# A change to a kernel

A Trainium2 kernel in Tile. Each change is traced through the code before it is run; then its result is given, and at the end why.

## The inputs

From the reference program:

~~~python
D_MODEL = 1024
BATCH = 1
SEQ = 256
DEPTH = 1
DEC_BATCH = 1
DEC_SEQ = 32
PAST_LEN = 256
CHUNK = 64
A_HEADS = 4
A_HEAD_DIM = 256
A_WIDTH = A_HEADS * A_HEAD_DIM
B_HEADS = 8
B_HEAD_DIM = 128
B_WIDTH = B_HEADS * B_HEAD_DIM
IDX_HEADS = 8
IDX_DIM = 64
TOPK_MAX = 256
Q_BLOCK = 16
N_BUCKETS = 32
MAX_DISTANCE = 128
LN_EPS = 1e-5
HEAD_NORM_EPS = 1e-6
DN_ALPHA = (2 * DEPTH) ** 0.25
DN_BETA = (8 * DEPTH) ** -0.25
COL_SIZES = (A_WIDTH, A_WIDTH, A_WIDTH, A_WIDTH, A_WIDTH, A_HEADS, A_HEADS,
             B_WIDTH, B_WIDTH, B_WIDTH, B_WIDTH, IDX_HEADS * IDX_DIM, IDX_DIM, IDX_HEADS,
             D_MODEL, D_MODEL)
IN_COLS = sum(COL_SIZES)
kernel_name = 'hybrid_mlstm_dsa_stream_step'
_drawn_inputs = setup_inputs
def setup_inputs(seed: int = 0) -> dict:
    key = jax.random.key(seed)
    ks = jax.random.split(key, 20)
    nrm = lambda i, shape: jax.random.normal(ks[i], shape, jnp.float32)
    return {
        'x_prompt': nrm(0, (BATCH, SEQ, D_MODEL)),
        'x_sample': nrm(1, (DEC_BATCH, DEC_SEQ, D_MODEL)),
        'cache_k': nrm(2, (DEC_BATCH, PAST_LEN, B_HEADS, B_HEAD_DIM)),
        'cache_v': nrm(3, (DEC_BATCH, PAST_LEN, B_HEADS, B_HEAD_DIM)),
        'cache_idx_k': nrm(4, (DEC_BATCH, PAST_LEN, IDX_DIM)),
        'state_C': nrm(5, (DEC_BATCH, A_HEADS, A_HEAD_DIM, A_HEAD_DIM)) * 0.1,
        'state_n': nrm(6, (DEC_BATCH, A_HEADS, A_HEAD_DIM)) * 0.5,
        'state_m': nrm(7, (DEC_BATCH, A_HEADS)),
        'w_in': nrm(8, (D_MODEL, IN_COLS)) * (D_MODEL ** -0.5),
        'b_gates': jnp.concatenate([0.1 * nrm(9, (A_HEADS,)),
                                    jnp.linspace(3.0, 6.0, A_HEADS, dtype=jnp.float32) + 0.01 * nrm(10, (A_HEADS,))]),
        'a_norm_g': 1.0 + 0.01 * nrm(11, (A_WIDTH,)),
        'w_out_a': nrm(12, (A_WIDTH, D_MODEL)) * (A_WIDTH ** -0.5) * DN_BETA,
        'w_out_b': nrm(13, (B_WIDTH, D_MODEL)) * (B_WIDTH ** -0.5) * DN_BETA,
        'w_o': nrm(14, (D_MODEL, D_MODEL)) * (D_MODEL ** -0.5) * DN_BETA,
        'rel_bias': 0.2 * nrm(15, (N_BUCKETS, B_HEADS)),
        'ln_g': 1.0 + 0.01 * nrm(16, (D_MODEL,)),
        'ln_b': 0.01 * nrm(17, (D_MODEL,)),
    }
def setup_inputs(seed=0):
    import zlib
    import numpy as np
    out = dict(_drawn_inputs(seed))
    spreads = {}
    factors = {'cache_k': 4.35,
     'cache_v': 3.473,
     'cache_idx_k': 3.929,
     'a_norm_g': 8.0,
     'w_out_b': 2.891,
     'rel_bias': 8.0,
     'ln_g': 5.714,
     'ln_b': 5.743}
    for name, (base, spread) in spreads.items():
        noise = np.random.default_rng([zlib.crc32(name.encode()), seed]).standard_normal(out[name].shape)
        drawn = base * np.exp(spread * noise) if base else spread * noise
        out[name] = __import__('jax').numpy.asarray(drawn.astype(out[name].dtype))
    for name, factor in factors.items():
        out[name] = (out[name] * factor).astype(out[name].dtype)
    return out
~~~

## The kernel

This version passes the check below. Parts that the changes do not touch are left out, as marked.

~~~python
from collections import defaultdict
from contextlib import ExitStack
import numpy as np
import concourse.bass as bass
import concourse.tile as tile
from concourse import mybir
from concourse._compat import with_exitstack
F32 = mybir.dt.float32
F32R = mybir.dt.float32r
BF = mybir.dt.bfloat16
AF = mybir.ActivationFunctionType
OP = mybir.AluOpType
AX = mybir.AxisListType
PSUM = bass.MemoryType.PSUM
DRAM = bass.MemoryType.DRAM
D = 1024
TP = 256
TS = 32
T = TP + TS
KT = D // 128
AH, AD = 4, 256
BH, BD = 8, 128
IH, ID = 8, 64
CHUNK = 64
WARM = 18
MID = 4
FIRST = 5
LEAD = T + 128 * FIRST
CALM = 8
PAST = 256
ALPHA = 2.0 ** 0.25
LN_EPS = 1e-5
HEAD_EPS = 1e-6
NREL = 416
REL0 = 287
RUNS = (8, 12, 16, 23, 32, 46, 64, 91)
MASK = -1e30
NOT_ADMISSIBLE = -3.0e38
TAKEN = -3.39e38
TAKEN_LIMIT = -3.2e38
SIZES = [("qa", 1024), ("ka", 1024), ("va", 1024), ("oa", 1024), ("za", 1024), ("ia", 4), ("fa", 4),
         ("qb", 1024), ("kb", 1024), ("vb", 1024), ("zb", 1024), ("qi", 512), ("ki", 64), ("wi", 8),
         ("ga", 1024), ("gb", 1024)]
START = {}
_o = 0
for _n, _s in SIZES:
    START[_n] = _o
    _o += _s
def tile_order():
    order = [("sm", 0)] + [("qi", j) for j in range(4)]
    for h in range(BH):
        order += [("qb", h), ("kb", h)]
    order += [("vb", k) for k in range(KT)]
    for h in range(AH):
        for n in ("qa", "ka"):
            order += [(n, 2 * h), (n, 2 * h + 1)]
    order += [("va", k) for k in range(KT)]
    order += [("zb", j) for j in range(8)]
    for h in range(AH):
        for j in (2 * h, 2 * h + 1):
            order += [("oa", j), ("za", j)]
    for j in range(8):
        order += [("gb", j), ("wb", j)]
    for j in range(8):
        order += [("ga", j), ("wa", j)]
    order += [("wo", k) for k in range(KT)]
    return order
ORDER = tile_order()
NT = len(ORDER)
POS = {t: i for i, t in enumerate(ORDER)}
def ap_of(t, offset, dims):
    return bass.AP(tensor=t.tensor, offset=t.offset + offset, ap=dims)
@with_exitstack
def body(ctx, tc, a, o):
    nc = tc.nc
    pe, act, dve, pool, sp = nc.tensor, nc.scalar, nc.vector, nc.gpsimd, nc.sync
    P = ctx.enter_context(tc.tile_pool(name="keep", bufs=1))
    ps = ctx.enter_context(tc.tile_pool(name="ps", bufs=1, space=PSUM))
    dr = ctx.enter_context(tc.tile_pool(name="dr", bufs=1, space=DRAM))
    ctx.enter_context(tc.manual_schedule())
    def sb(name, shape, dt=F32, tag=None, bufs=1):
        return P.tile(shape, dt, name=name, tag=tag or name, bufs=bufs)
    def bank(name, n=512):
        return ps.tile([128, 512], F32, name=name, tag="side", bufs=6)
    jobs = defaultdict(list)
    procs = []
    def at(slot, fn, *args):
        jobs[slot].append((fn, args))
    def start(slot, gen):
        at(slot, procs.append, gen)
    store, lazy = {}, {}
    stage = {}
    split = {}
    high = set()
    loaded = set()
    def load_tile(t):
        if t >= NT or t in loaded:
            return
        loaded.add(t)
        stage[t] = sb(f"wst{t}", [128, KT * 128], tag="wst", bufs=8)
        sp.dma_start(stage[t], a["w"][:, t - FIRST])
    def pair(name):
        return (sb(f"wh{name}", [128, KT * 128], F32R, tag="wh", bufs=4),
                sb(f"wl{name}", [128, KT * 128], F32R, tag="wl", bufs=4))
    def split_hi(t):
        if t >= NT or t in high:
            return
        load_tile(t)
        split[t] = pair(t)
        act.copy(split[t][0], stage[t])
        high.add(t)
    def split_lo(t):
        if t >= NT:
            return
        wh, wl = split[t]
        dve.tensor_tensor(wl, stage[t], wh.bitcast(F32), OP.subtract)
    xh = sb("xh", [128, KT, T], F32R)
    xl = sb("xl", [128, KT, T], F32R)
    warm = sb("warm", [128, 256], BF)
    dve.memset(warm, 0.0)
    wp = bank("warm_p")
    def keep_warm(n):
        for _ in range(n):
            pe.matmul(wp[:, :256], lhsT=warm[:, :128], rhs=warm, start=True, stop=True)
    keep_warm(WARM)
    early = sb("early", [128, 2064], tag="v1l")
    bms = early[:, 512:1088].rearrange("p (g t) -> p g t", g=2)
    kiT = early[:, 1088:1376]
    cki = early[:, 1376:1632]
    early2 = sb("early2", [8, NREL + 40], tag="vaT")
    rtab, rbt = early2[:, 0:NREL], early2[:, NREL:]
    lead = [sb(f"wst_k{k}", [128, KT * 128], tag="wst", bufs=8) for k in range(KT)]
    cut = T + 128
    sp.dma_start(lead[0][:, 0:cut], a["first"][:, 0, 0:cut])
    act.dma_start(lead[0][:, cut:LEAD], a["first"][:, 0, cut:])
    for k in range(1, KT):
        sp.dma_start(lead[k][:, 0:LEAD], a["first"][:, k])
    leads = []
    for k in range(KT):
# ... lines 140 to 145 left out
        if k == 0:
            dve.tensor_tensor(wl[:, 0:128], raw[:, T:cut], wh[:, 0:128].bitcast(F32), OP.subtract)
        p = cut if k == 0 else T
        act.copy(wh[:, p - T:LEAD - T], raw[:, p:LEAD])
        dve.tensor_tensor(wl[:, p - T:LEAD - T], raw[:, p:LEAD], wh[:, p - T:LEAD - T].bitcast(F32), OP.subtract)
# ... lines 151 to 156 left out
    load_tile(FIRST + 3)
    ident, smask = cst[:, 0:128], cst[:, 128:160]
    sp.dma_start(rbt, a["rel_bias"])
    load_tile(FIRST + 4)
    for c in range(2):
        sp.dma_start(cki[64 * c:64 * c + 64], a["cache_idx_k"])
    ang = sb("ang", [128, 8])
    at(40, lambda: sp.dma_start(ang, a["a_norm_g"]))
    def bias_table():
        r = rtab
        row = dr.tile([8, 384], F32, name="rrow")
        rows = dr.tile([8, 320], F32, name="rrows")
        scr = dr.tile([128, 8, 384], F32, name="rscr")
        scs = dr.tile([TS, 8, 320], F32, name="rscs")
        pool.tensor_copy(r[:, REL0 - 7:REL0 + 1], rbt[:, 32:40])
        pool.tensor_copy(r[:, REL0 + 1:REL0 + 8], rbt[:, 17:24])
        for i, n in enumerate(RUNS):
            end = RUNS[i + 1] if i < 7 else 288
            pool.tensor_copy(r[:, REL0 - end + 1:REL0 - n + 1], rbt[:, 8 + i:9 + i].to_broadcast([8, end - n]))
            end = min(end, 129)
            pool.tensor_copy(r[:, REL0 + n:REL0 + end], rbt[:, 24 + i:25 + i].to_broadcast([8, end - n]))
            if i == 3:
                yield
        yield
        sp.dma_start(row, r[:, REL0 - 255:REL0 + 129])
        sp.dma_start(rows, r[:, 0:320])
        yield
        yield
        for c in range(0, 128, 64):
            sp.dma_start(scr[c:c + 64], ap_of(row, 0, [[0, 64], [1, 8 * 384]]))
            yield
        sp.dma_start(scs, ap_of(rows, 0, [[0, TS], [1, 8 * 320]]))
        yield
        yield
# ... lines 191 to 199 left out
        yield
        pool.tensor_copy(bm[:, :, 256:384], bm[:, :, 128:256])
    start(8, bias_table())
    wn = sb("wn", [128, 8])
    wp0 = sb("wp0", [128, 4])
    ws = sb("ws", [128, 2])
    gnat = sb("gnat", [128, 2, 3, 4])
    gns = sb("gns", [128, 3])
    wms = sb("wms", [128, TS])
# ... lines 209 to 211 left out
    def evac_small(p):
        sm = early[:, 1632:1920]
        store["sm"] = sm
        act.copy(sm, p[:, :T])
        at(cur[0] + 1, small_parts)
    def small_parts():
        sm = store["sm"]
# ... lines 219 to 225 left out
        store["ig"], store["z"] = ig, z
        act.activation(ig, sm[64:68], AF.Identity, bias=small[:, 0:1])
        dve.tensor_scalar(z, sm[96:100], small[:, 1:2], None, op0=OP.add)
        start(cur[0] + 1, gates())
        procs.append(index_weights())
        at(cur[0] + 3, lambda: sp.dma_start(o["idx_k"], kiT[0:64]))
    def index_weights():
        rows = dr.tile([8, T], F32, name="rwi")
        sp.dma_start(rows, store["sm"][68:76])
        yield
        sp.dma_start(wn, ap_of(rows, 128, [[1, 128], [T, 8], [1, 1]]))
        for e in range(2):
            sp.dma_start(wp0[64 * e:64 * e + 64], ap_of(rows, e * T + 64, [[1, 64], [2 * T, 4], [1, 1]]))
        yield
        for i in range(4):
            sp.dma_start(ws[32 * i:32 * i + 32], ap_of(rows, 2 * i * T + TP, [[1, TS], [T, 2], [1, 1]]))
        c8 = float(np.float32(IH ** -0.5))
        for w in (wn, wp0):
# ... lines 244 to 246 left out
    def gates():
# ... lines 248 to 281 left out
        g, emn, wst, u, tail = (gt[:, i] for i in (0, 1, 2, 3, 5))
# ... lines 283 to 291 left out
        act.activation(emn, m, AF.Exp, scale=-1.0)
# ... lines 293 to 297 left out
        rows = dr.tile([6, 4, T], F32, name="rgate")
# ... lines 299 to 329 left out
    def evac_qi(j, p):
        act.copy(qis[:, j], p[:, TP:T])
        half = (slice(0, 64), slice(64, 128))
        parts = [(e, slice(t0, t1), slice(c, c + t1 - t0))
                 for e, t0, t1, c in ((0, 64, 128, 128), (0, 128, 256, 0), (1, 64, 256, 192))]
        for e, new, c in parts:
            act.copy(qst[half[e], j, c], p[half[e], new])
        for e, new, c in parts:
            own, other = half[e], half[1 - e]
            dve.tensor_tensor(qst[other, j, c], p[own, new], qst[own, j, c].bitcast(F32), OP.subtract)
# ... lines 340 to 342 left out
        srel = [sb(f"srel{i}", [128, T], tag="ba", bufs=2) for i in range(2)]
# ... lines 344 to 420 left out
    def load_cache_k():
        lazy["ckT"] = sb("ckT", [128, 8, PAST], tag="a4")
        sp.dma_start(lazy["ckT"], a["cache_k"])
    at(18, load_cache_k)
    at(22, lambda: sp.dma_start(cv, a["cache_v"]))
    scale = float(np.float32(BD ** -0.5))
    def two_parts(name, src, hi_tag, lo_tag, bufs=1):
        hi, lo = (sb(f"{name}{n}", list(src.shape), F32R, tag=t, bufs=bufs) for n, t in (("h", hi_tag), ("l", lo_tag)))
        act.copy(hi, src)
        dve.tensor_tensor(lo, src, hi.bitcast(F32), OP.subtract)
        return hi, lo
    def three(out, lh, ll, rh, rl, first=True, last=True):
        pe.matmul(out, lhsT=lh, rhs=rh, start=first, stop=False)
        pe.matmul(out, lhsT=lh, rhs=rl, start=False, stop=False)
        pe.matmul(out, lhsT=ll, rhs=rh, start=False, stop=last)
    def sample_logits():
        two = range(2)
        lazy["as"] = q = [bank(f"as{g}") for g in two]
        for c, keys in ((slice(0, 256), lazy["ckT"]), (slice(256, T), kbT[:, :, TP:T])):
            for g in two:
                for i in range(4):
                    h = 4 * g + i
                    pe.matmul(q[g][32 * i:32 * i + 32, c], lhsT=qbT[:, h, TP:T], rhs=keys[:, h], start=True, stop=True)
    def attn_sample():
        while "masked" not in store:
            yield
        two = range(2)
        q = lazy["as"]
        lgs = []
        for g in two:
            lg = sb(f"lgs{g}", [128, 384], tag="lg", bufs=3)[:, :T]
            lgs.append(lg)
            st = sb(f"sts{g}", [128, 4], tag="st", bufs=3)
            dve.scalar_tensor_tensor(lg, q[g][:, :T], scale, bms[:, g], op0=OP.mult, op1=OP.add)
            dve.tensor_reduce(st[:, 0:1], lg, axis=AX.X, op=OP.max, negate=True)
            act.activation(lg, lg, AF.Exp, bias=st[:, 0:1], accum_out=st[:, 2:3])
            dve.reciprocal(st[:, 1:2], st[:, 2:3])
            dve.tensor_scalar(lg, lg, st[:, 1:2], None, op0=OP.mult)
        pts = [sb(f"pst{g}", [128, 384], tag="kw", bufs=2) for g in two]
        for g in two:
            dve.memset(pts[g][:, 256:384], 0.0)
        yield
        yield
        p = [bank(f"aspt{g}") for g in two]
        for g in two:
            for b in two:
                pe.transpose(p[g][:, 128 * b:128 * b + 128], lgs[g][:, 128 * b:128 * b + 128], ident)
        for g in two:
            pe.transpose(p[g][:TS, 256:384], lgs[g][:, 256:T], ident)
        for g in two:
            act.copy(pts[g][:, 0:256], p[g][:, 0:256])
            for i in range(4):
                r = slice(32 * i, 32 * i + 32)
                act.copy(pts[g][r, 256 + 32 * i:288 + 32 * i], p[g][:TS, 256 + 32 * i:288 + 32 * i])
        yield
        q = [bank(f"os{g}") for g in two]
        for g in two:
            for b in range(3):
                for i in range(4):
                    c = slice(128 * (4 * g + i), 128 * (4 * g + i) + 128)
                    pe.matmul(q[g][32 * i:32 * i + 32, 0:128],
                              lhsT=pts[g][:, 128 * b + 32 * i:128 * b + 32 * i + 32],
                              rhs=cv[:, b, c] if b < 2 else vs[:, g], start=(b == 0), stop=(b == 2))
        on = [sb(f"on{g}", [128, 128], tag="ba", bufs=2) for g in two]
        for g in two:
            act.copy(on[g], q[g][:, 0:128])
        yield
        p = bank("ost")
        for g in two:
            pe.transpose(p[:, 128 * g:128 * g + 128], on[g], ident)
        act.copy(obT[:, :, TP:T], p[:, 0:256].rearrange("p (h t) -> p h t", h=8))
    def attn(h):
        while "masked" not in store:
            yield
        bm = store["bm"]
        qh, ql = two_parts(f"q{h}", qbT[:, h, 128:256], "qph", "qpl")
        kh, kl = two_parts(f"k{h}", kbT[:, h, 0:256], "kph", "kpl")
        yield
        q = bank(f"al{h}")
        pe.matmul(q[:, 256:384], lhsT=qbT[:, h, 0:128], rhs=kbT[:, h, 0:128], start=True, stop=True)
        three(q[:, 0:256], qh, ql, kh, kl)
        lg = sb(f"lg{h}", [128, 384], tag="lg", bufs=3)
        st = sb(f"st{h}", [128, 8], tag="st", bufs=3)
        dve.scalar_tensor_tensor(lg, q[:, :384], scale, bm[:, h], op0=OP.mult, op1=OP.add)
        parts = (slice(0, 256), slice(256, 384))
        for i, s in enumerate(parts):
            dve.tensor_reduce(st[:, i:i + 1], lg[:, s], axis=AX.X, op=OP.max, negate=True)
# ... lines 508 to 515 left out
        vh, vl = two_parts(f"v{h}", vn[:, 0, 128 * h:128 * h + 128], "vph", "vpl")
        p = bank(f"apt{h}")
        for i, c in enumerate((256, 0, 128)):
            pe.transpose(p[:, 128 * i:128 * i + 128], lg[:, c:c + 128], ident)
        pt = sb(f"pt{h}", [128, 128], tag="sw", bufs=2)
        ph, pl = (sb(f"pt{n}{h}", [128, 256], F32R, tag="hn", bufs=2) for n in "hl")
        act.copy(ph, p[:, 0:256])
        act.copy(pt, p[:, 256:384])
        dve.tensor_tensor(pl, p[:, 0:256], ph.bitcast(F32), OP.subtract)
        yield
        c = slice(128 * h, 128 * h + 128)
        q = bank(f"av{h}")
        three(q[:, 0:256], vh, vl, ph, pl, last=False)
        pe.matmul(q[:, 128:256], lhsT=vn[:, 1, c], rhs=pt, start=False, stop=True)
        act.copy(obT[:, h, 0:TP], q[:, 0:TP])
    qaT = sb("qaT", [128, 8, T], tag="a3")
    kaT = sb("kaT", [128, 8, T])
    def load_states():
        lazy["stC"] = sb("stC", [128, 4, 2, 257])
        sp.dma_start(lazy["stC"], a["state_C"])
    def load_state():
        lazy["v1h"] = sb("v1h", [128, AH, 2, 258], F32R, tag="cv")
        lazy["v1l"] = sb("v1l", [128, AH, 2, 258], F32R, tag="v1l")
        pool.memset(lazy["v1h"][:, :, :, 256:258].bitcast(F32), 1.0)
        pool.memset(lazy["v1l"][:, :, :, 256:258].bitcast(F32), 0.0)
    at(POS["zb", 7], load_state)
    at(POS["qa", 6], load_states)
    def mlstm(h):
        d = slice(2 * h, 2 * h + 2)
        qh, ql = two_parts(f"qa{h}", qaT[:, d, 0:256], "kw", "kw", 2)
        kh, kl = two_parts(f"ka{h}", kaT[:, d, 0:128], "kph", "kpl")
        yield
        yield
        GT = lazy["GT"]
        s = bank(f"s{h}")
        for kd in range(2):
            three(s[:, 0:256], kh[:, kd], kl[:, kd], qh[:, kd], ql[:, kd], kd == 0, kd == 1)
        for kd in range(2):
            pe.matmul(s[:, 256:384], lhsT=kaT[:, 2 * h + kd, 128:256], rhs=qaT[:, 2 * h + kd, 128:256],
                      start=(kd == 0), stop=(kd == 1))
        sw = sb(f"sw{h}", [128, 384], tag="sw", bufs=2)
        dve.tensor_tensor(sw, s[:, 0:384], wmat[:, h], OP.mult)
        yield
        swh = sb(f"swh{h}", [128, 384], F32R, tag="lg", bufs=3)
        swl = sb(f"swl{h}", [128, 384], F32R, tag="lg", bufs=3)
        act.copy(swh, sw)
        dve.tensor_tensor(swl, sw, swh.bitcast(F32), OP.subtract)
        v1h, v1l = lazy["v1h"][:, h], lazy["v1l"][:, h]
        v = lazy["va"][:, :, 256 * h:256 * h + 256]
        act.copy(v1h[:, :, 0:256], v)
        dve.tensor_tensor(v1l[:, :, 0:256], v, v1h[:, :, 0:256].bitcast(F32), OP.subtract)
        yield
        yield
        num = [bank(f"n{h}{b}") for b in range(2)]
        for lb, c, sb_ in ((0, 0, 0), (1, 128, 0), (1, 256, 1)):
            first, last = sb_ == 0, sb_ == lb
            c = slice(c, c + 128)
            pe.matmul(num[lb][:, :258], lhsT=swh[:, c], rhs=v1h[:, sb_], start=first, stop=False)
            pe.matmul(num[lb][:, :258], lhsT=swh[:, c], rhs=v1l[:, sb_], start=False, stop=False)
            pe.matmul(num[lb][:, :258], lhsT=swl[:, c], rhs=v1h[:, sb_], start=False, stop=last)
        hn = yield from head_norm(h, num, gnat[:, :, 1, h], tag="hn", bufs=2)
        yield
        while "state_done" not in store or cur[0] <= POS["za", 2 * h + 1] + 1:
            yield
        bah, bal = branch_a()
        ba = []
        for vb in range(2):
            p = bank(f"ht{h}{vb}")
            c = slice(128 * vb, 128 * vb + 128)
            for b in range(2):
                pe.transpose(p[:, 128 * b:128 * b + 128], hn[:, b, c], ident)
            ba.append(sb(f"ba{h}{vb}", [128, TP], tag="ba", bufs=2))
            dve.tensor_tensor(ba[vb], p[:, :TP], GT[:, 2 * h + vb, :TP], OP.mult)
        yield
        for vb in range(2):
            j = 2 * h + vb
            act.copy(bah[:, j, :TP], ba[vb])
            dve.tensor_tensor(bal[:, j, :TP], ba[vb], bah[:, j, :TP].bitcast(F32), OP.subtract)
    def k_weighted(h):
        if h == 0:
            lazy["kwh"] = sb("kwh", [128, AH, 2, 256], F32R, tag="a1")
            lazy["kwl"] = sb("kwl", [128, AH, 2, 256], F32R, tag="a3")
        kwh, kwl = lazy["kwh"][:, h], lazy["kwl"][:, h]
        p = bank(f"kt{h}")
        for kd in range(2):
            for b in range(2):
                pe.transpose(p[:, 256 * b + 128 * kd:256 * b + 128 * kd + 128],
                             kaT[:, 2 * h + kd, 128 * b:128 * b + 128], ident)
        for b in range(2):
            k = slice(256 * b, 256 * b + 256)
            act.activation(kwh[:, b], p[:, k], AF.Identity, scale=gnat[:, b, 2, h:h + 1])
            dve.scalar_tensor_tensor(kwl[:, b], p[:, k], gnat[:, b, 2, h:h + 1], kwh[:, b].bitcast(F32),
                                     op0=OP.mult, op1=OP.subtract)
    def state_prompt(h):
        kwh, kwl, v1h, v1l = (lazy[n][:, h] for n in ("kwh", "kwl", "v1h", "v1l"))
        if h == 0:
            lazy["oc"] = sb("oc_all", [128, AH, 2, 257], tag="a6")
        oc = lazy["oc"][:, h]
        for kd in range(2):
            p = ps.tile([128, 512], F32, name=f"c{h}{kd}", tag="proj", bufs=2)
            k = slice(128 * kd, 128 * kd + 128)
            for b in range(2):
                pe.matmul(p[:, :258], lhsT=kwh[:, b, k], rhs=v1h[:, b], start=(b == 0), stop=False)
                pe.matmul(p[:, :258], lhsT=kwh[:, b, k], rhs=v1l[:, b], start=False, stop=False)
                pe.matmul(p[:, :258], lhsT=kwl[:, b, k], rhs=v1h[:, b], start=False, stop=(b == 1))
            act.copy(oc[:, kd], p[:, :257])
            if h == AH - 1:
                act.dma_start(o["C_prompt"][:, h, kd:kd + 1], oc[:, kd:kd + 1])
        if h < AH - 1:
            act.dma_start(o["C_prompt"][:, h], oc)
    def branch_a():
        if "bah" not in lazy:
            lazy["bah"] = sb("bah", [128, 8, T], F32R, tag="a1")
            lazy["bal"] = sb("bal", [128, 8, T], F32R, tag="a6")
        return lazy["bah"], lazy["bal"]
    def head_norm(h, num, emn, **kw):
        n = len(num)
        bs = sb(f"bs{h}", [128, n, 6], tag="bs", bufs=2)
        ag = sb(f"ag{h}", [128, n, 2], tag="ag", bufs=2)
        dd = sb(f"dd{h}", [128, n, 2], tag="dd", bufs=2)
        hn = sb(f"hn{h}", [128, n, 256], **kw)
        for b in range(n):
            dve.bn_stats(bs[:, b], num[b][:, 0:256])
            dve.tensor_copy(dd[:, b, 0:1], num[b][:, 256:257])
            dve.bn_aggr(ag[:, b], bs[:, b])
        d0, d1 = dd[:, :, 0], dd[:, :, 1]
        dve.scalar_tensor_tensor(d1, d0, -1.0, d0, op0=OP.mult, op1=OP.max)
        dve.tensor_tensor(d1, d1, emn, OP.max)
        dve.tensor_mul(d0, d1, d1)
        dve.scalar_tensor_tensor(d0, d0, HEAD_EPS, ag[:, :, 1], op0=OP.mult, op1=OP.add)
        pool.tensor_tensor(d1, d0, mhalf[:, :n], OP.pow)
        yield
        dve.scalar_tensor_tensor(d0, ag[:, :, 0], -1.0, d1, op0=OP.mult, op1=OP.mult)
        for b in range(n):
            act.activation(hn[:, b], num[b][:, 0:256], AF.Identity, bias=dd[:, b, 0:1], scale=dd[:, b, 1:2])
        return hn
    def sample_scores():
        lazy["ss"] = s = bank("ss")
        for h in range(AH):
            for kd in range(2):
                pe.matmul(s[32 * h:32 * h + 32, 0:TS], lhsT=kaT[:, 2 * h + kd, TP:T], rhs=qaT[:, 2 * h + kd, TP:T],
                          start=(kd == 0), stop=(kd == 1))
    def mlstm_sample():
        stC = lazy["stC"]
        q3 = qaT[:, :, TP:T]
        s = lazy["ss"]
        tail = sb("tail", [128, 2, 4, TS], tag="ba", bufs=2)
        for kd in range(2):
            pool.tensor_copy(tail[:, kd], kaT[:, kd:8:2, TP:T])
        sw = sb("sws", [128, 128], tag="sw", bufs=2)
        dve.memset(sw, 0.0)
        for h in range(AH):
            r = slice(32 * h, 32 * h + 32)
            dve.tensor_tensor(sw[r, r], s[r, 0:TS], wms[r], OP.mult)
        qs = sb("qs", [128, 8, TS])
        for h in range(AH):
            dve.tensor_tensor(qs[:, 2 * h:2 * h + 2], q3[:, 2 * h:2 * h + 2],
                              qscale[:, h:h + 1, :].to_broadcast([128, 2, TS]), OP.mult)
        yield
        p = bank("vks")
        v1 = sb("v1s", [128, 258], tag="v1s")
        dve.memset(v1[:, 256:258], 1.0)
        for kd in range(2):
            pe.transpose(p[:, 128 * kd:128 * kd + 128], tail[:, kd].rearrange("p h t -> p (h t)"), ident)
        act.copy(v1[:, 0:256], lazy["vas"])
        kw = sb("kws", [128, 258], tag="sw", bufs=2)
        dve.tensor_scalar(kw[:, 0:256], p[:, 0:256], gns[:, 2:3], None, op0=OP.mult)
        yield
        stk = sb("stk", [96, 2, AH, 258], F32R, tag="a6")
        cst_k, cst_v = stk[:, 0, :, 0:256], stk[:, 1]
        hi = [sb(f"hi{i}", [128, 258], F32R, tag="hn", bufs=2) for i in range(2)]
        for i, (src, n) in enumerate(((kw, 256), (v1, 258))):
            act.copy(hi[i][:, :n], src[:, :n])
            for h in range(AH):
                r = slice(32 * h, 32 * h + 32)
                dst = stk[:, i, h, :n]
                lo, hh = ((64, (0, 32)), (32, (0, 64)))[i]
                dve.tensor_tensor(dst[lo:lo + 32], src[r, :n], hi[i][r, :n].bitcast(F32), OP.subtract)
                for c in hh:
                    act.copy(dst[c:c + 32], src[r, :n])
                if h % 2:
                    yield
        num = bank("ns")
        pe.matmul(num[:, :257], lhsT=sw, rhs=v1[:, :257], start=True, stop=False)
        for kd in range(2):
            for h in range(AH):
                pe.matmul(num[32 * h:32 * h + 32, :257], lhsT=qs[:, 2 * h + kd], rhs=stC[:, h, kd],
                          start=False, stop=(kd == 1))
        hn = yield from head_norm("s", [num], gns[:, 1:2])
        yield
        for h in range(AH):
            k, v = cst_k[:, h], cst_v[:, h]
            for kd in range(2):
                p = bank(f"cs{h}{kd}")
                pe.matmul(p[:, :258], lhsT=k[:, 128 * kd:128 * kd + 128], rhs=v, start=True, stop=True)
                dve.scalar_tensor_tensor(stC[:, h, kd], stC[:, h, kd], decb[:, h:h + 1], p[:, :257],
                                         op0=OP.mult, op1=OP.add)
            yield
        store["state_done"] = True
        at(cur[0] + 2, lambda: sp.dma_start(o["C_sample"], stC))
        while cur[0] <= POS["za", 7] + 1:
            yield
        GT = lazy["GT"]
        bah, bal = branch_a()
        p = bank("hts")
        for vb in range(2):
            pe.transpose(p[:, 128 * vb:128 * vb + 128], hn[:, 0, 128 * vb:128 * vb + 128], ident)
        ba = sb("bas", [128, 2, 4, TS], tag="ba", bufs=2)
        for vb in range(2):
            dve.tensor_tensor(ba[:, vb], p[:, 128 * vb:128 * vb + 128].rearrange("p (h t) -> p h t", h=4),
                              GT[:, vb:8:2, TP:T], OP.mult)
        yield
        for vb in range(2):
            act.copy(bah[:, vb:8:2, TP:T], ba[:, vb])
            dve.tensor_tensor(bal[:, vb:8:2, TP:T], ba[:, vb], bah[:, vb:8:2, TP:T].bitcast(F32), OP.subtract)
    mhalf = sb("mhalf", [128, 3])
    at(20, lambda: dve.memset(mhalf, -0.5))
    tmp_sig = {}
    def halves(hi, lo, j, v):
        act.copy(lazy[hi][:, j], v)
        dve.tensor_tensor(lazy[lo][:, j], v, lazy[hi][:, j].bitcast(F32), OP.subtract)
    def natural_copies(dst, p):
        for i in (2, 0, 1, 3):
            act.copy(dst[:, i // 2, 512 * (i % 2):512 * (i % 2) + 512], p[i])
    def evac(t, p):
        n, j = ORDER[t]
        if p is None:
            return
        q = None if n in ("vb", "va") else p[:, :T]
        if n == "sm":
            evac_small(p)
        elif n == "qi":
            evac_qi(j, p)
        elif n == "qb":
            act.copy(qbT[:, j], q)
        elif n == "kb":
            act.copy(kbT[:, j], q)
            if j == BH - 1:
                at(t + 3, lambda: sp.dma_start(o["k"], kbT))
        elif n == "vb":
            if j == KT - 1:
                natural_copies(vn, p)
                act.copy(vs, p[4][:, 0:256].rearrange("p (g c) -> p g c", g=2))
                at(t + 5, lambda: sp.dma_start(o["v"][0:TP].rearrange("(b p) c -> p b c", p=128), vn[:, 0:2]))
                for g in range(2):
                    at(t + 5, lambda g=g: sp.dma_start(
                        ap_of(o["v"], TP * D + 512 * g, [[128, 4], [D, TS], [1, 128]]), vs[:, g]))
        elif n == "qa":
            act.copy(qaT[:, j], q)
        elif n == "ka":
            act.mul(kaT[:, j], q, AD ** -0.5)
        elif n == "va":
            if j == KT - 1:
# ... lines 769 to 781 left out
        elif n == "oa":
            if j == 0:
                lazy["GT"] = sb("GT", [128, 8, T], tag="a5")
            act.activation(lazy["GT"][:, j], q, AF.Sigmoid)
        elif n == "za":
            sg = sb(f"sg{t}", [128, T], tag="sg", bufs=3)
            act.activation(sg, q, AF.Sigmoid)
            dve.scalar_tensor_tensor(sg, q, ang[:, j:j + 1], sg, op0=OP.mult, op1=OP.mult)
            dve.tensor_tensor(lazy["GT"][:, j], lazy["GT"][:, j], sg, OP.mult)
        elif n in ("gb", "ga"):
            sg = sb(f"sg{t}", [128, T], tag="sg", bufs=3)
            act.activation(sg, q, AF.Sigmoid)
            tmp_sig[n, j] = sg
        elif n == "wb":
            if j == 0:
                lazy["mB"] = sb("mB", [128, 8, T], tag="a3")
            dve.tensor_tensor(lazy["mB"][:, j], q, tmp_sig["gb", j], OP.mult)
        elif n == "wa":
            if j == 0:
# ... lines 801 to 805 left out
            dve.tensor_tensor(sg, sg, lazy["mB"][:, j], OP.add)
            pool.tensor_copy(lazy["mxs"][:, j], sg[:, TP:T])
            halves("mxh", "mxl", j, sg)
    def moving(n):
        if n == "wb":
            return lazy["bbh"], lazy["bbl"]
        if n == "wa":
            return lazy["bah"], lazy["bal"]
        return xh, xl
    def product(t, side):
        n, j = ORDER[t]
        if n == "wo":
# ... lines 818 to 820 left out
            return None
        if n in ("vb", "va"):
            return values(t, n, j, side)
        h, l = moving(n)
        wh, wl = split.pop(t)
        p = out_bank(t)
        for k in range(KT):
            if k == MID:
                side()
            c = slice(128 * k, 128 * k + 128)
            pe.matmul(p[:, :T], lhsT=wh[:, c], rhs=h[:, k], start=(k == 0), stop=False)
            pe.matmul(p[:, :T], lhsT=wh[:, c], rhs=l[:, k], start=False, stop=False)
            pe.matmul(p[:, :T], lhsT=wl[:, c], rhs=h[:, k], start=False, stop=(k == KT - 1))
        return p
    def values(t, n, k, side):
        if k == 0:
            b = [bank(f"{n}p{i}") for i in range(3)]
            lazy["vp"] = b[:2] + [out_bank(t) for _ in range(2)] + b[2:]
        banks = lazy["vp"]
        wh, wl = split.pop(t)
        for i in range(4):
            if i == 2:
                side()
            r = slice(128 * (i // 2), 128 * (i // 2) + 128)
            c = slice(512 * (i % 2), 512 * (i % 2) + 512)
            pe.matmul(banks[i], lhsT=xh[:, k, r], rhs=wh[:, c], start=(k == 0), stop=False)
            pe.matmul(banks[i], lhsT=xh[:, k, r], rhs=wl[:, c], start=False, stop=False)
            pe.matmul(banks[i], lhsT=xl[:, k, r], rhs=wh[:, c], start=False, stop=(k == KT - 1))
        if k % 4 == 3:
            for kk in range(k - 3, k + 1):
                g = 2 if n == "vb" else 1
                w = stage[t - k + kk].rearrange("p (g i c) -> p i g c", g=g, i=4)
                for i in range(4):
                    pe.matmul(banks[4][32 * i:32 * i + 32, 0:256].rearrange("p (g c) -> p g c", g=g),
                              lhsT=xs0[:, kk], rhs=w[:, i], start=(kk == 0), stop=(kk == KT - 1))
        if k < KT - 1:
            return None
        if n == "vb":
            sample_logits()
        else:
            sample_scores()
        return banks
    def natural(t, rows, columns=(0, 1)):
        k = t - POS["wo", 0]
        if k == 0:
            lazy["yp", rows] = [bank(f"yn{rows}{c}") for c in range(2 if rows < 2 else 1)]
        wh, wl = split[t]
        h, l = lazy["mxh"], lazy["mxl"]
        first, last = k == 0, k == KT - 1
        three_ = ((h, wh), (h, wl), (l, wh))
        if rows < 2:
            r = slice(128 * rows, 128 * rows + 128)
            for c in columns:
                p = lazy["yp", rows][c]
                c = slice(512 * c, 512 * c + 512)
                for i, (x, w) in enumerate(three_):
                    pe.matmul(p, lhsT=x[:, k, r], rhs=w[:, c], start=first and i == 0, stop=last and i == 2)
            return
        p, = lazy["yp", rows]
        for q in range(4):
            pe.matmul(p[32 * q:32 * q + 32, 0:256], lhsT=lazy["mxs"][:, k], rhs=stage[t][:, 256 * q:256 * q + 256],
                      start=first, stop=last)
    def out_bank(t):
        if t < FIRST:
            return bank(f"pj{t}")
        return ps.tile([128, 512], F32, name=f"pj{t}", tag="proj", bufs=2)
    def first_products():
        p = [out_bank(t) for t in range(FIRST)]
        for k, (wh, wl) in enumerate(leads):
            for tiles in ((0,), (1, 2, 3, 4)) if k == 0 else (range(FIRST),):
                for w, x in ((wh, xh), (wh, xl), (wl, xh)):
                    for t in tiles:
                        new = slice(CHUNK if ORDER[t][0] == "qi" else 0, T)
                        pe.matmul(p[t][:, new], lhsT=w[:, 128 * t:128 * t + 128], rhs=x[:, k, new],
                                  start=(k == 0 and w is wh and x is xh), stop=(k == KT - 1 and w is wl))
        return p
    def load_tail():
        lazy["xn"] = sb("xn", [128, 2, D], tag="vaT")
        sq = sb("sq", [128, 4, 256], tag="stC")
        lazy["zs"], lazy["gs"], lazy["bs"], lazy["xs"] = (sq[:, i] for i in range(4))
        lazy["bst"] = sb("bst", [128, 2, 2, 6], tag="sg", bufs=3)
        lazy["bss"] = sb("bss", [128, 4, 6])
        sp.dma_start(lazy["xn"], a["x_nat"][0:TP].rearrange("(b p) c -> p b c", p=128))
        sp.dma_start(lazy["xs"], ap_of(a["x_nat"], TP * D, [[256, 4], [D, TS], [1, 256]]))
    def load_affine():
        lazy["z"] = sb("z_", [128, 2, D], tag="xl")
        gb = sb("lngb", [128, 2, D], tag="xh")
        lazy["g"], lazy["b"] = gb[:, 0], gb[:, 1]
        for n, src in (("g", "ln_g"), ("b", "ln_b")):
            sp.dma_start(lazy[n], ap_of(a[src], 0, [[0, 128], [1, D]]))
            for q in range(4):
                sp.dma_start(lazy[n + "s"][32 * q:32 * q + 32], ap_of(a[src], 256 * q, [[0, 32], [1, 256]]))
    at(POS["ga", 3], load_tail)
    at(POS["wo", 0], load_affine)
    def statistics(b, r, records):
        mv = sb(f"mv{b}", [128, 2])
        nr = sb(f"nr{b}", [128, 2])
        dve.bn_aggr(mv[r], records)
        dve.tensor_scalar(mv[r, 1:2], mv[r, 1:2], LN_EPS, None, op0=OP.add)
        pool.tensor_tensor(nr[r, 1:2], mv[r, 1:2], mhalf[r, 0:1], OP.pow)
        return mv, nr
    def finish():
        z, zs, bst, bss = lazy["z"], lazy["zs"], lazy["bst"], lazy["bss"]
        g, be = lazy["g"], lazy["b"]
        def residual(b, c):
            half = slice(512 * c, 512 * c + 512)
            dve.scalar_tensor_tensor(z[:, b, half], lazy["xn"][:, b, half], ALPHA, lazy["yp", b][c],
                                     op0=OP.mult, op1=OP.add)
            dve.bn_stats(bst[:, b, c], z[:, b, half])
        def centred(b):
            mv, nr = statistics(b, slice(0, 128), bst[:, b].rearrange("p a b -> p (a b)"))
            dve.scalar_tensor_tensor(z[:, b], z[:, b], mv[:, 0:1], g, op0=OP.subtract, op1=OP.mult)
            return nr[:, 1:2]
        def scaled(b, rs):
            for c in (slice(0, 512), slice(512, 1024)):
                dve.scalar_tensor_tensor(z[:, b, c], z[:, b, c], rs, be[:, c], op0=OP.mult, op1=OP.add)
        def put(b, c):
            c = slice(512 * c, 512 * c + 512)
            sp.dma_start(o["y"][128 * b:128 * b + 128, c], z[:, b, c])
        late = range(NT - 4, NT)
        for rows in (0, 2, 1):
            for c in range(2 if rows < 2 else 1):
                for t in late if rows < 2 else range(POS["wo", 0], NT):
                    natural(t, rows, (c,))
        for c in range(2):
            residual(0, c)
        rs = centred(0)
        p, = lazy["yp", 2]
        r = slice(96, 128)
        dve.scalar_tensor_tensor(zs, lazy["xs"], ALPHA, p[:, 0:256], op0=OP.mult, op1=OP.add)
        dve.bn_stats(bss[:, 3], zs)
        for q in range(3):
            dve.tensor_copy(bss[r, q], bss[32 * q:32 * q + 32, 3])
        mv, nr = statistics(2, r, bss[r].rearrange("p a b -> p (a b)"))
        for q in range(4):
            pool.tensor_copy(nr[32 * q:32 * q + 32, 0:1], mv[r, 0:1])
        for q in range(3):
            pool.tensor_copy(nr[32 * q:32 * q + 32, 1:2], nr[r, 1:2])
        scaled(0, rs)
        for c in range(2):
            put(0, c)
        residual(1, 0)
        dve.scalar_tensor_tensor(zs, zs, nr[:, 0:1], lazy["gs"], op0=OP.subtract, op1=OP.mult)
        dve.scalar_tensor_tensor(zs, zs, nr[:, 1:2], lazy["bs"], op0=OP.mult, op1=OP.add)
        sp.dma_start(ap_of(o["y"], TP * D, [[256, 4], [D, TS], [1, 256]]), zs)
        residual(1, 1)
        rs = centred(1)
        state_prompt(1)
        scaled(1, rs)
        for c in range(2):
            put(1, c)
        for h in range(2, AH):
            state_prompt(h)
    start(FIRST + 3, index())
    s0 = POS["vb", 7] + 4
    start(s0 - 2, attn_sample())
    for h in range(BH):
        start(s0 + 2 + (5 * h) // 2, attn(h))
    for h in range(AH):
        start(POS["za", 2 * h + 1] - 4, mlstm(h))
    start(POS["zb", 2], mlstm_sample())
    for h in range(AH):
        at(POS["wo", 0] + h, k_weighted, h)
    at(POS["wo", 0] + 3, state_prompt, 0)
    cur = [0]
    def side():
        for fn, args in jobs.pop(cur[0], []):
            fn(*args)
        for g in list(procs):
            if next(g, StopIteration) is StopIteration:
                procs.remove(g)
    def free_from(i):
        n, j = ORDER[i - 8]
        return POS[n, j | 3] if n in ("vb", "va") else 0
    first = first_products()
    for t in (FIRST, FIRST + 1):
        split_hi(t)
        split_lo(t)
    split_hi(FIRST + 2)
    held = {FIRST: (0, 1), FIRST + 1: (2,), FIRST + 2: (3,), FIRST + 3: (4,)}
    for t in range(FIRST, NT - 4):
        cur[0] = t
        for i in range(FIRST, t + 10):
            if free_from(i) <= t:
                load_tile(i)
        if FIRST < t < CALM:
            evac(t - 1, prev)
        for i in held.get(t, ()):
            evac(i, first[i])
        split_hi(t + 3)
        split_lo(t + 2)
        if t >= CALM:
            evac(t - 1, prev)
        prev = product(t, side)
    split_lo(NT - 2)
    split_hi(NT - 1)
    split_lo(NT - 1)
    finish()
    assert not procs and not jobs, (procs, jobs)
def constants():
    cst = np.zeros((128, 160), np.float32)
    i = np.arange(128)
    cst[i, i] = 1.0
    s, l = np.meshgrid(i, i, indexing="ij")
    cst[:, 128:160] = np.tile(np.where(s > l, MASK, 0.0)[:TS, :TS], (4, 1))
    return cst
def pack_weights(x, w_in, w_out_a, w_out_b, w_o):
# ... lines 1028 to 1030 left out
    for t, (n, j) in enumerate(ORDER):
# ... lines 1032 to 1037 left out
        if n == "wo":
            w[:, t] = w_o[128 * j:128 * j + 128].reshape(128, KT, 128)
            continue
        if n in ("vb", "va"):
            w[:, t] = w_in[128 * j:128 * j + 128, START[n]:START[n] + D].reshape(128, KT, 128)
            continue
        if n in START:
            src, c = w_in, START[n] + 128 * j
        else:
            src, c = {"wa": w_out_a, "wb": w_out_b}[n], 128 * j
        w[:, t] = src[:, c:c + 128].reshape(KT, 128, 128).transpose(1, 0, 2)
    first[:, :, T:] = w[:, :FIRST].transpose(0, 2, 1, 3).reshape(128, KT, 128 * FIRST)
    return first, np.ascontiguousarray(w[:, FIRST:]).reshape(128, NT - FIRST, KT * 128)
def kernel(x_prompt, x_sample, cache_k, cache_v, cache_idx_k, state_C, state_n, state_m,
           w_in, b_gates, a_norm_g, w_out_a, w_out_b, w_o, rel_bias, ln_g, ln_b):
    import concourse.bacc as bacc
    from concourse.bass_utils import run_bass_kernel_spmd
    f = lambda v: np.asarray(v)
    c = np.ascontiguousarray
    x = np.concatenate([f(x_prompt)[0], f(x_sample)[0]], axis=0)
# ... lines 1058 to 1080 left out
    for name, v in ins.items():
        arrays["in_" + name] = v
        a[name] = nc.dram_tensor("in_" + name, v.shape, mybir.dt.from_np(v.dtype), kind="ExternalInput").ap()
    for name, shape in outs.items():
        o[name] = nc.dram_tensor("out_" + name, shape, F32, kind="ExternalOutput").ap()
# ... lines 1086 to 1096 left out
    return tuple(c(t[None]) for t in (
        y[:TP], y[TP:], k[:TP], v[:TP], ki[:TP], cp[:, :, :256], cp[:, :, 256], m[:, 0],
        k[TP:], v[TP:], ki[TP:], cs[:, :, :256], cs[:, :, 256], m[:, 1]))
~~~

## The check

Each version is built for the chip and then run in the instruction-level simulator with its race detector on. The run must end, and the outputs must be finite and agree with the reference within bounds. A version can fail by a data race, a semaphore race, a deadlock, NaN or inf, wrong values, a read of memory that it has not written, or a refusal by the build. The simulator fills memory that was never written with NaN and refuses most reads of bytes that still belong to an earlier tile. Tile gives a tile its slot at its first write; tiles of one tag take their slots in the order in which the code first writes them, while other ready work may be reordered; a deadlock over slots is found when the kernel is built.

## Change 1, to the kernel above

~~~diff
--- before.py
+++ after.py
@@ -88,6 +88,11 @@
         jobs[slot].append((fn, args))
     def start(slot, gen):
         at(slot, procs.append, gen)
+    quads = tuple(slice(32 * i, 32 * i + 32) for i in range(4))
+    def carry(out, turned, rows):
+        for i in rows:
+            for k in range(4):
+                pool.tensor_copy(out(quads[k], quads[i]), turned(quads[i], quads[k]))
     store, lazy = {}, {}
     stage = {}
     split = {}
@@ -575,36 +580,46 @@
             pe.matmul(num[lb][:, :258], lhsT=swl[:, c], rhs=v1h[:, sb_], start=False, stop=last)
         hn = yield from head_norm(h, num, gnat[:, :, 1, h], tag="hn", bufs=2)
         yield
+        turned = qaT[:, d, 0:TP] if h < AH - 1 else sb("ht", [128, 2, 256], tag="kw", bufs=2)
+        for b in range(2):
+            dve.transpose(turned[:, b], hn[:, b])
+        turned = turned.rearrange("p b (v k) -> p v b k", v=2)
+        hT = hn.rearrange("p v (b k) -> p v b k", b=2)
+        carry(lambda p, c: hT[p, :, :, c], lambda p, c: turned[p, :, :, c], range(4))
+        yield
+        yield
         while "state_done" not in store or cur[0] <= POS["za", 2 * h + 1] + 1:
             yield
         bah, bal = branch_a()
         ba = []
         for vb in range(2):
-            p = bank(f"ht{h}{vb}")
-            c = slice(128 * vb, 128 * vb + 128)
-            for b in range(2):
-                pe.transpose(p[:, 128 * b:128 * b + 128], hn[:, b, c], ident)
             ba.append(sb(f"ba{h}{vb}", [128, TP], tag="ba", bufs=2))
-            dve.tensor_tensor(ba[vb], p[:, :TP], GT[:, 2 * h + vb, :TP], OP.mult)
+            dve.tensor_tensor(ba[vb], hn[:, vb], GT[:, 2 * h + vb, :TP], OP.mult)
         yield
         for vb in range(2):
             j = 2 * h + vb
             act.copy(bah[:, j, :TP], ba[vb])
             dve.tensor_tensor(bal[:, j, :TP], ba[vb], bah[:, j, :TP].bitcast(F32), OP.subtract)
+    def k_natural():
+        for h in range(AH):
+            k = kaT[:, 2 * h:2 * h + 2, 0:TP]
+            turned = sb(f"kn{h}", [128, 2, TP], tag="kw", bufs=2)
+            for i in range(2):
+                dve.transpose(turned[:, i], k[:, i])
+            turned = turned.rearrange("p d (b k) -> p b d k", b=2)
+            kn = k.rearrange("p b (d k) -> p b d k", d=2)
+            for i in range(4):
+                carry(lambda p, c: kn[p, :, :, c], lambda p, c: turned[p, :, :, c], (i,))
+                yield
     def k_weighted(h):
         if h == 0:
             lazy["kwh"] = sb("kwh", [128, AH, 2, 256], F32R, tag="a1")
             lazy["kwl"] = sb("kwl", [128, AH, 2, 256], F32R, tag="a3")
         kwh, kwl = lazy["kwh"][:, h], lazy["kwl"][:, h]
-        p = bank(f"kt{h}")
-        for kd in range(2):
-            for b in range(2):
-                pe.transpose(p[:, 256 * b + 128 * kd:256 * b + 128 * kd + 128],
-                             kaT[:, 2 * h + kd, 128 * b:128 * b + 128], ident)
         for b in range(2):
-            k = slice(256 * b, 256 * b + 256)
-            act.activation(kwh[:, b], p[:, k], AF.Identity, scale=gnat[:, b, 2, h:h + 1])
-            dve.scalar_tensor_tensor(kwl[:, b], p[:, k], gnat[:, b, 2, h:h + 1], kwh[:, b].bitcast(F32),
+            k = kaT[:, 2 * h + b, 0:TP]
+            act.activation(kwh[:, b], k, AF.Identity, scale=gnat[:, b, 2, h:h + 1])
+            dve.scalar_tensor_tensor(kwl[:, b], k, gnat[:, b, 2, h:h + 1], kwh[:, b].bitcast(F32),
                                      op0=OP.mult, op1=OP.subtract)
     def state_prompt(h):
         kwh, kwl, v1h, v1l = (lazy[n][:, h] for n in ("kwh", "kwl", "v1h", "v1l"))
@@ -713,7 +728,7 @@
             yield
         store["state_done"] = True
         at(cur[0] + 2, lambda: sp.dma_start(o["C_sample"], stC))
-        while cur[0] <= POS["za", 7] + 1:
+        while cur[0] <= POS["za", 7] + 2:
             yield
         GT = lazy["GT"]
         bah, bal = branch_a()
@@ -979,6 +994,7 @@
     for h in range(AH):
         start(POS["za", 2 * h + 1] - 4, mlstm(h))
     start(POS["zb", 2], mlstm_sample())
+    start(POS["gb", 6], k_natural())
     for h in range(AH):
         at(POS["wo", 0] + h, k_weighted, h)
     at(POS["wo", 0] + 3, state_prompt, 0)
~~~

### Trace

1. Hunks in order.
   - `quads`, `carry`: four 32-slices, and a helper issuing Pool copies between partition quadrants.
   - `mlstm`: the two `ht` banks (PSUM tag `side`) and PE transposes go. In their place come DVE transposes of `hn` into `qaT[:, d, 0:TP]` (tag `a3`) for h = 0..2, or into a `kw` tile for h = 3, then 16 Pool copies back into `hn` and two more yields. `ba` now reads `hn`.
   - `k_natural`: new generator, tiles `kn{h}` in tag `kw`, rewrites `kaT[:, :, 0:TP]`.
   - `k_weighted`: bank `kt{h}` goes; it reads `kaT`.
   - `mlstm_sample`: the wait limit moves from +1 to +2.
   - `start(POS["gb", 6], k_natural())`.

2. Positions. sm is 0, qi 1-4, qb/kb 5-20, vb 21-28, qa/ka 29-44, va 45-52, zb 53-60. Then oa j is 61+2j, za j 62+2j, gb j 77+2j, wb j 78+2j, ga j 93+2j, wa j 94+2j, wo 109-116, NT 117. So za1, za3, za5, za7 are 64, 68, 72, 76, and gb6 is 89. `mlstm(h)` starts at 60, 64, 68, 72.

3. Does the turn give a true transpose? The Trainium skill (VectorE, the three transpose paths) says DVE transposes each 32×32 block on its own. So turned[32i+a, 32k+b] = in[32i+b, 32k+a]. `carry` writes out(partitions quad k, columns quad i) from turned(partitions quad i, columns quad k), so out[32k+a, 32i+b] = in[32i+b, 32k+a]. With i=0, k=3: out[96+a, b] = in[b, 96+a]. Each (i, k) is covered once, 16 pairs. This is the full 128×128 transpose.

4. Axes for `hn`. Source is [token, block b, 256 values]. `"p b (v k) -> p v b k"` names turned as (v, b, k), with k the value column. `hT` = `"p v (b k) -> p v b k"` names the destination (v, b, token). So hn[value, v, 128b+token] results, and `hn[:, vb]` matches the old `p[:, :TP]`, whose columns 128b came from block b. The product with `GT[:, 2 * h + vb, :TP]` keeps its meaning. Both operands start at partition 0, so no quadrant mismatch arises.

5. Axes for `kaT`. Source is [channel, d, token 0..255]. `"p d (b k) -> p b d k"` with `kn` = `"p b (d k) -> p b d k"` puts [token, b, 128d+channel]. The old bank held `256 * b + 128 * kd`. `kaT[:, 2 * h + b, 0:TP]` is the same 256 columns. Row width 288 against 256 used: the range stays inside each row.

6. Is the in-place rewrite safe? In `mlstm` both DVE transposes read `hn` before any Pool copy writes it, and the copies read only `turned`. In `k_natural` both `dve.transpose(turned[:, i], k[:, i])` precede all four carries, so later slots read the saved copy and not the half-rewritten `kaT`. The framework orders DVE read before Pool write by its tile tracking. No Pool copy reads what another Pool copy of the same group wrote, so the warning about unsynchronised Q7 cores has no pair here. The earlier Pool `pow` feeds `dd`, not these.

7. Operand legality. Pool touches only SBUF (`hn`, `qaT`, `kw`, `kaT`). Patterns are 32 partitions × 2 × 2 × 32, starts at 0/32/64/96. Different input and output partitions on Pool: `pool.tensor_copy(nr[32 * q:...], mv[r, 0:1])` is the same kind of operand, and dim 0 steps one row in both. DVE transposes take [128,256] fp32, both dims divisible by 32 as the skill's table requires. Whether fp32 is accepted, the Trainium skill does not say; nothing it states forbids it.

8. Slots of `mlstm`. From start s: parts at s, nothing at s+1, scores at s+2, splits at s+3, nothing at s+4, `num` and first half of `head_norm` at s+5, `hn` at s+6, turn and carry at s+7, nothing at s+8, the while test at s+9. So the turns fall at 67, 71, 75, 79 and `ba` at 69, 73, 77, 81.

9. Does anything still need `qaT` when it becomes scratch? For h the score matmuls and `two_parts` read it at s+2 and s, before s+7. Each h owns `d`, so h=0's write at 67 leaves rows 2..7 for h=1 to 3. Sample columns `TP:T` are not touched. `mB` takes tag `a3` at `evac(78)`, t=79. The last `qaT` access is h=2's carry at 75. For h=3, at 79 and after that evac, the code takes `kw` instead. An access of `qaT` after `mB` would have been a deadlock over the slot of `a3`; the `h < AH - 1` condition closes it.

10. Tag `kw`, 2 bufs. `qa3h`, `qa3l` are written at 72, last read at 74. `ht` is written and read at 79. `kn0` begins at 89, then 93, 97, 101, each finished within four slots. Size is 2048 bytes per partition, the same as the `qa` parts, so no growth.

11. Tag `hn`, 2 bufs. Writes at 66, 70, 74, 78; last reads at 69, 73, 77, 81. No overlap beyond one live tile. The `hi` tiles end at 60.

12. Tag `ba`, 2 bufs, is where the delay could bite. `mlstm_sample` starts at 55: yields at 55, 56, four at 57-60, 61, 62, states at 63-66, and `state_done` at 67. Its final part runs at the first slot with cur > 78, so 79. h=2 writes ba at 77 and reads them at 78. With the old limit, `bas` would be requested at 78, and the sample generator stands earlier in `procs` than `mlstm(2)`, so `bas` would have come before the reads. With 79, `bas` follows them. It is read at 80, and h=3's two tiles come at 81. Order ba20, ba21, bas, ba30, ba31: each reused slot has its last reader earlier in the code.

13. While test with later arrival: h=0 at 69 finds `state_done` from 67 and 69 > 65. h=1 at 73 > 69, h=2 at 77 > 73, h=3 at 81 > 77. `branch_a` first runs at 69; `stk` in `a6` was last read at 66. h=3's halves are at 82, sample's at 80; `wa` starts at 94. All `bah` columns exist by then. `GT` is read at 81; its next tag user may stand in the left-out `evac` lines for wa, no earlier than t=95.

14. `kaT` readers. `mlstm(3)` reads it up to 74, `tail` at 55, `sample_scores` at 52. The rewrite covers 89-104 (h=0 at 89-92, h=3 at 101-104); the generator ends at 105. `k_weighted(0)` is at 109, so every block is natural, and `procs` is empty for the final assert. No printed line reads the transposed `kaT` between.

15. PSUM. Banks `ht` and `kt` are removed with their readers, so `side` only sees fewer tiles. `kwh` takes its scale from `gnat` as before, and the DVE residual has inputs `k` and `kwh` both at partition 0. The closures in `carry` run at once, so the rebound `turned` is the right view. `attn`, `evac` and `product` are partly left out; their unseen lines are not judged.

16. Weighing. No fault was found. The riskiest access is the scratch write into `qaT`, closed by `if h < AH - 1 else sb("ht"...)`; next is the `ba` rotation, closed by `POS["za", 7] + 2`. The residual doubt is fp32 DVE transpose legality and hidden lines. The forecast is a pass.

Verdict before the run: it passes the check (chance of passing: 88 in 100).

### Result

The version passed the check. It also gave the right result on a Trainium2 chip.

## Why change 1 passed

A near version deadlocked:

~~~text
DeadlockException: Deadlock detected!
Tile bas_3777 (needed by I-3778, InstTensorTensor from kernel.py::740) is waiting for a slot of tag 'ba' of pool 'keep' (bufs=2); all of that tag's slots are held by ba20_3711, ba21_3713.
Tile wst89_3855 (needed by I-3856, InstDMACopy from kernel.py::106) is waiting for a slot of tag 'wst' of pool 'keep' (bufs=8); all of that tag's slots are held by wst81_3442, wst82_3482, wst83_3547, wst84_3597, wst85_3656, wst86_3688, wst87_3753, wst88_3799.
Tile pj80_3863 (needed by I-3864, InstMatmult from kernel.py::846) is waiting for a slot of tag 'proj' of pool 'ps' (bufs=2); all of that tag's slots are held by pj78_3761, pj79_3807.
[cut]
~~~

From that version to this one:

~~~diff
--- before.py
+++ after.py
@@ -729,5 +729,5 @@
         store["state_done"] = True
         at(cur[0] + 2, lambda: sp.dma_start(o["C_sample"], stC))
-        while cur[0] <= POS["za", 7] + 1:
+        while cur[0] <= POS["za", 7] + 2:
             yield
         GT = lazy["GT"]
~~~

The change holds because of `while cur[0] <= POS["za", 7] + 2:`. `mlstm(h)` gains two slots of delay between the turn and `ba`, so `mlstm(2)`, started at 68, writes `ba20` and `ba21` at slot 77 and reads them into `bah` and `bal` at 78.

The tag `ba` has `bufs=2`. `mlstm_sample` entered `procs` at 55, so in any slot it runs before `mlstm(2)`. `POS["za", 7]` is 76. With `+ 1`, its last part starts at 78 and writes `bas` before the code has written the reads of `ba20` and `ba21`. With `+ 2`, it starts at 79, after those reads, and `bas` is itself read at 80, before `mlstm(3)` writes its pair at 81.

The near version's message says exactly this: `bas_3777` waits for a slot of `ba`, "held by ba20_3711, ba21_3713". The waits of `wst89_3855` and `pj80_3863` are likely consequences of that block. The deciding rule is that under `tc.manual_schedule()` each engine issues its instructions in code order, so a write that waits for a slot which only later instructions on its engine free, as the DVE write of `bas` here waits for the DVE reads of `ba20` and `ba21`, deadlocks the build. In the kernel before the change, `mlstm(2)` wrote its pair at 75 and read it at 76, two slots ahead of `bas` at 78.

The scratch use of `qaT` ends at 75, before `mB` takes tag `a3` at 79, and `k_natural` ends its rewrite at 104, before `k_weighted(0)` at 109.

The trace in hindsight. Step 12 decided it: it derived `bas` at 78 under the old limit, ahead of the reads by `mlstm(2)`, and 79 under the new one. The near version's message names the same tiles. Step 16 ranked the `qaT` scratch above this rotation, but both were closed with their lines. Recounted, the slots 67, 71, 75, 79 for the turns, 69, 73, 77, 81 for `ba` and 89 to 104 for `k_natural` all stand. The result settles step 7's doubt: the fp32 `dve.transpose` was built, passed the simulator and gave the right result on the chip. Step 13's next user of `GT`'s tag and step 15's partly hidden functions rested on left-out lines; no fault showed there in this run.

To carry over. When a change adds yields to a generator that holds tiles of a shared tag, recount the slot of each write and last read for every generator using that tag. Include their order in `procs`, because a request placed in code before the holder's last read can deadlock the build.
